# A change to a kernel

A Trainium2 kernel in Tile. Each change is traced through the code before it is run; then its result is given, and at the end why.

## The inputs

From the reference program:

~~~python
D_MODEL = 1024
BATCH = 1
SEQ = 256
DEPTH = 2
HEAD_DIM = 64
N_HEADS = 4
BRANCH_WIDTH = N_HEADS * HEAD_DIM
N_BRANCHES = 4
Q_BLOCK = 128
RMS_EPS = 1e-6
DSW_PATTERNS = ((128, 1), (512, 4), (2048, 16))
MLA_Q_RANK = 192
MLA_KV_RANK = 128
MLA_NOPE_DIM = 64
MLA_ROPE_DIM = 32
MLA_V_DIM = 64
ROPE_THETA = 10000.0
NSA_CMP_BLOCK = 32
NSA_CMP_STRIDE = 16
NSA_CMP_HIDDEN = 128
NSA_SEL_BLOCK = 64
NSA_TOP_N = 16
NSA_WINDOW = 512
NSA_KV_DIM = 64
NSA_FORCE_SCORE = 1e9
N_ALIBI_HEADS = 8
D_IN = sum(w for _, w in IN_SPLITS)
N_MIXERS = 2
N_ATTN_LAYERS = (DEPTH + 1) // 2
N_RWKV_LAYERS = DEPTH // 2
DA_HEADS = 8
DA_HEAD_DIM = D_MODEL // (2 * DA_HEADS)
DA_QBLOCK = 128
RMS_EPS_2 = 1e-5
RW_HEAD = 64
RW_HEADS = D_MODEL // RW_HEAD
RW_DECAY_LORA = max(32, int(round(1.8 * D_MODEL ** 0.5 / 32)) * 32)
RW_AAA_LORA = max(32, int(round(1.8 * D_MODEL ** 0.5 / 32)) * 32)
RW_MV_LORA = max(32, int(round(1.3 * D_MODEL ** 0.5 / 32)) * 32)
RW_GN_EPS = 64e-5
MOE_GROUPS = 4
def setup_inputs(seed=0):
    out = dict(first_inputs(seed))
    for name, value in second_inputs(seed + 1).items():
        if name != "x":
            out[name + "_2"] = value
    return out
def setup_inputs(seed=0):
    import zlib
    import numpy as np
    out = dict(_drawn_inputs(seed))
    spreads = {}
    factors = {'mla_q_norm': 7.563,
     'mla_kv_norm': 4.418,
     'nsa_b1': 8.0,
     'nsa_b2': 6.786,
     'b_merge': 8.0,
     'attn_subln_g_2': 6.259,
     'rw_w1_2': 8.0,
     'rw_w2_2': 8.0,
     'rw_a0_2': 5.66,
     'rw_k_k_2': 8.0,
     'rw_k_a_2': 7.034,
     'rw_lnx_g_2': 22.492,
     'rw_lnx_b_2': 24.318,
     'moe_rg_b_2': 8.0,
     'moe_re_b_2': 8.0}
    for name, (base, spread) in spreads.items():
        noise = np.random.default_rng([zlib.crc32(name.encode()), seed]).standard_normal(out[name].shape)
        drawn = base * np.exp(spread * noise) if base else spread * noise
        out[name] = __import__('jax').numpy.asarray(drawn.astype(out[name].dtype))
    for name, factor in factors.items():
        out[name] = (out[name] * factor).astype(out[name].dtype)
    return out
~~~

## The kernel

This version passes the check below. Parts that the changes do not touch are left out, as marked.

~~~python
import math
from contextlib import ExitStack
import numpy as np
import concourse.bass as bass
import concourse.tile as tile
from concourse import mybir
F32 = mybir.dt.float32
F32R = mybir.dt.float32r
I32 = mybir.dt.int32
AF = mybir.ActivationFunctionType
OP = mybir.AluOpType
AX = mybir.AxisListType
PSUM = bass.MemoryType.PSUM
D = 1024
# ... lines 15 to 33 left out
NAMES1 = ("aq", "ak", "cqs", "small", "cv", "av", "ga", "gb", "cq", "c4", "w1k", "w1v", "gc", *_mg(0),
          "dq", "dk", "dv", "gd", *_mg(1), *_mg(2), *_mg(3), *_four("wo"))
NAMES_A = ["q0", "k0", "v0", "v1", "q1", "k1", "q2", "k2", "v2", "v3", "q3", "k3", *_four("wo")]
NAMES_R = ("lw0", "lw1", *_four("v"), *_four("r"), "lg2", *_four("k"), *_four("wo"))
BASE_A = 2 * len(NAMES1)
BASE_R = BASE_A + len(NAMES_A)
def _block1_layer(inp, l):
# ... lines 41 to 47 left out
    unit = lambda *n: _kn(cat(*n)).reshape(128, 2048)
# ... lines 49 to 55 left out
    ch = {
        "aq": unit("a_q"), "ak": unit("a_k"), "cqs": unit("b_cq", "c_g", "b_kpe", z(D, 20)), "small": small,
        "cv": unit("c_vs", "c_vw", "b_ckv"), "av": unit("a_v"), "ga": unit("a_gate"), "gb": unit("b_gate"),
        "cq": unit("c_q"), "c4": unit("c_kc", "c_vc", "c_ks", "c_kw"), "gc": unit("c_gate"),
        "dq": unit("d_q"), "dk": unit("d_k"), "dv": unit("d_v"), "gd": unit("d_gate"),
# ... lines 61 to 63 left out
    for i in range(4):
        ch[f"br{i}"] = _kn(inp["w_branch"][l, i]).reshape(128, 2048)
        for j in range(4):
            ch[f"mg{i}{j}"] = un(inp["w_merge"][l, i], j)
        ch[f"wo{i}"] = un(inp["w_out"][l], i)
    ch = [ch[n] for n in NAMES1]
    vec = z(128, NV1)
    def put(name, a):
        vec[:a.shape[0], V1[name]:V1[name] + a.shape[1]] = a
    put("g", _col(inp["norm_g"][l]))
    put("bm", _col(inp["b_merge"][l].reshape(-1)))
    qn = inp["mla_q_norm"][l]
    put("qn", qn[:128, None])
    vec[:64, V1["qn"] + 1] = qn[128:]
    put("kvn", inp["mla_kv_norm"][l][:, None])
    put("b1", np.ascontiguousarray(inp["nsa_b1"][l].T))
    b2 = inp["nsa_b2"][l]
# ... lines 81 to 87 stand in the diff
DBG = None
def _tables():
    t = np.arange(S)
    slopes = (2.0 ** (-8.0 * (np.arange(8) + 1) / 8)).astype(np.float32)
    p = np.arange(128)[:, None]
    d = p + 128 - np.arange(256)[None, :]
    blocks, off = [], 0
    def add(name, a):
        nonlocal off
        a = np.ascontiguousarray(a, np.float32).reshape(128, -1)
        C1[name] = (off, a.shape[1])
        blocks.append(a)
        off += a.shape[1]
    add("ident", np.eye(128))
    causal = np.where(d >= 0, 0.0, NEG)
    m = (d <= 128) * 1.0 + (d % 4 == 0) + (d % 16 == 0)
    ok = (d >= 0) & (m > 0)
# ... lines 105 to 131 left out
ROWS = ("fng", "ln1_g0", "ln1_b0", "ln2_g0", "ln2_b0", "ln1_g1", "ln1_b1", "ln2_g1", "ln2_b1", "lnx_g", "lnx_b")
def _rwkv_layer(inp):
# ... lines 134 to 138 left out
    lw = np.concatenate([fl(g("w1")), fl(g("a1")), np.concatenate([g("w2"), g("a2")], axis=0), fl(g("g1")),
                         z(128, 768)], axis=1)
    ch = {"lw0": lw[:, :2048], "lw1": lw[:, 2048:],
          "lg2": np.concatenate([g2[:128], np.concatenate([g2[128:], z(96, D)])], axis=1)}
# ... lines 143 to 150 left out
def _tables3():
    blocks, off = [], 0
    def add(name, a):
# ... lines 154 to 156 left out
        blocks.append(a)
        off += a.shape[1]
    s, t = np.arange(128)[:, None] % 64, np.arange(64)[None, :]
    same = np.arange(128)[:, None] // 64 == np.arange(128)[None] // 64
# ... lines 161 to 176 left out
def _attn_layer(inp):
# ... lines 178 to 180 left out
    ws = {"q": w[:, :D], "k": w[:, D:2 * D], "v": w[:, 2 * D:]}
# ... lines 182 to 189 left out
def _tables2():
    blocks, off = [], 0
    def add(name, a):
# ... lines 193 to 195 left out
        blocks.append(a)
# ... lines 197 to 199 left out
    add("slot", np.broadcast_to(c - SHIFT, (128, 128)))
# ... lines 201 to 212 left out
def layout(inp):
# ... lines 214 to 216 left out
    for l in range(2):
        ch, vec = _block1_layer(inp, l)
        wd += ch
        v1.append(vec)
# ... lines 221 to 227 left out
    rows = {"fng": inp["final_norm_g"]}
    for l in range(2):
        for n in ("ln1_g", "ln1_b", "ln2_g", "ln2_b"):
            rows[f"{n}{l}"] = inp[n + "_2"][l]
    rows["lnx_g"], rows["lnx_b"] = inp["rw_lnx_g_2"][0], inp["rw_lnx_b_2"][0]
    for i, n in enumerate(COLS):
        vec2[:, 96 + 8 * i:104 + 8 * i] = _col(rows[n])
    out["rows"] = np.stack([rows[n] for n in ROWS])
# ... lines 236 to 239 left out
    for l in range(2):
        rw.append(_kn(np.concatenate([inp["moe_rg_w_2"][l], inp["moe_re_w_2"][l]], axis=1)).reshape(128, 288))
# ... lines 242 to 247 left out
    we = np.empty((2, 32, 6, 128, 2, D), np.float32)
    we[:, :, 0:4] = gu.reshape(2, 32, 4, 2, 128, D).transpose(0, 1, 2, 4, 3, 5)
    we[:, :, 4:6] = dn.reshape(2, 32, 2, 2, 128, D).transpose(0, 1, 2, 4, 3, 5)
    out["we"] = we.reshape(2, 32, 6, 128, 2048)
    out["x"] = np.ascontiguousarray(inp["x"].reshape(2, 128, D).transpose(1, 0, 2))
# ... lines 253 to 256 left out
class K:
    def __init__(self, ctx, tc, A):
        self.tc, self.nc, self.A = tc, tc.nc, A
# ... lines 260 to 262 left out
        self.ring = pool("ring", NR_A)
        self.res = pool("res", 1)
        self.ps = self.aff = None
        self.wb = WB
        nt = A["tab"].shape[1]
# ... lines 268 to 270 left out
    def dbg(self, name, ap):
        if DBG is None:
# ... lines 273 to 275 left out
        DBG.append("dbg_" + name)
# ... lines 277 to 280 left out
    def pst(self, shape, dtype, name, tag, bufs=None):
        tag = self.pstags.get(tag, tag)
        return self.ps.tile(shape, dtype, name=name, tag=tag, bufs=self.psbufs[tag])
    def use_psum(self, pool, bufs, tags={}):
# ... lines 285 to 287 left out
    def row(self, pool, name, tag="row", c=slice(0, D)):
        n = c.stop - c.start
        t = pool.tile([128, n], F32, name="row", tag=tag, bufs={"u": 1}.get(tag[0], 2))
        i = ROWS.index(name)
        self.nc.scalar.dma_start(t, self.A["rows"][i:i + 1, c].to_broadcast([128, n]))
        return t
    def col(self, name):
        i = 96 + 8 * COLS.index(name)
        return self.vec2[:, i:i + 8]
    def ln_stats(self, pool, u, n):
        nc = self.nc
        V = nc.vector
        st = pool.tile([128, 2, D // n, 6], F32, name="lnst", tag="lnst")
# ... lines 301 to 304 left out
        def end(x, final=None, late=False):
# ... lines 306 to 308 left out
            for t in range(2):
                if late:
                    for i in range(D // n):
# ... lines 312 to 319 left out
            for t in range(2):
                m, r_ = mv[:, t, 0:1], r[:, t:t + 1]
                for h in range(2):
                    c = slice(512 * h, 512 * h + 512)
                    o = x[:, t, c]
                    if final is None:
# ... lines 326 to 345 left out
    def turn(self, x, out, tag):
        nc = self.nc
        for k2 in range(4):
            ps = self.mm_ps(tag)
            for j in range(2):
                for t in range(2):
                    f = 128 * (2 * k2 + j)
                    nc.tensor.transpose(ps[:, j, 128 * t:128 * t + 128], x[:, t, f:f + 128], self.ident)
            for j in range(2):
                self.rescale(out(2 * k2 + j), ps[:, j], 2 * k2 + j, j)
    def rescale(self, out, src, kk, vector):
        nc = self.nc
        if self.aff is None:
            (nc.vector.tensor_copy if vector else nc.scalar.copy)(out, src)
            return
        g, b = (self.col(n)[:, kk:kk + 1] for n in self.aff)
        if vector:
# ... lines 363 to 372 stand in the diff
    def load(self, i):
        w = self.ring.tile([128, 2048], F32, name="w", tag="w")
        self.nc.sync.dma_start(w, self.A["wd"][i])
        return w
    def split(self, pool, src, n, tag, bufs, shape=None):
        nc = self.nc
        hi = pool.tile([128, n], F32R, name=tag + "h", tag=tag + "h", bufs=bufs)
        lo = pool.tile([128, n], F32R, name=tag + "l", tag=tag + "l", bufs=bufs)
        v = (lambda a: a) if shape is None else (lambda a: a.rearrange("p (k n) -> p k n", k=shape))
        nc.scalar.copy(v(hi), src)
        nc.vector.tensor_sub(v(lo), src, v(hi.bitcast(F32)))
        return hi, lo
    def parts_w(self, pool, w):
        return [lambda h=h: self.split(pool, w[:, 1024 * h:1024 * h + 1024], 1024, "w", self.wb) for h in range(2)]
    def units(self, seq):
        names, order, made = [n for n, _ in seq], [], {}
# ... lines 389 to 400 left out
        def unit(name):
            i = names.index(name)
            while name not in start:
                reach(len(order))
            p = start[name]
            reach(len(order))
            n = (start[names[i + 1]] if i + 1 < len(names) else len(order)) - p
            return (part(p + q) for q in range(n))
        return unit
# ... lines 410 to 415 left out
    def fm(self, ps, w, hT):
        hh, hl = hT
        for i, (wh, wl) in enumerate(w):
# ... lines 419 to 425 left out
    def tm(self, ps, w, hT):
        hh, hl = hT
        for i, (wh, wl) in enumerate(w):
# ... lines 429 to 444 left out
    def split_T(self, pool, src, g, name, bufs=1):
# ... lines 446 to 449 left out
        for k2 in range(4):
            ps = self.pst([128, 2, 256], F32, name="tp", tag="t")
            for j in range(2):
                k = 2 * k2 + j
                for t in range(2):
                    nc.tensor.transpose(ps[:, j, 128 * t:128 * t + 128], src[:, t, 128 * k:128 * k + 128], ident)
            for j in range(2):
                k = 2 * k2 + j
                if g is None:
# ... lines 459 to 465 left out
def softmax_unit(k, pool, sp, strip, gate, norm=True):
# ... lines 467 to 470 left out
    for i, (a, b) in enumerate(((0, 256), (256, 384))):
# ... lines 472 to 477 left out
    if gate is not None:
# ... lines 479 to 481 left out
    for i, (a, b) in enumerate(((0, 256), (256, 384))):
        nc.vector.tensor_scalar(p[:, a:b], p[:, a:b], st[:, 4 + i:5 + i], None, op0=OP.mult)
    return p, None
def transpose_p(k, pool, p, bufs=2):
# ... lines 486 to 503 left out
def block1_layer(k, P, l, x):
    nc, tc = k.nc, k.tc
    if True:
# ... lines 507 to 512 left out
        xs = P.tile([128, 2, D], F32, name="xs", tag="xs")
        for t in range(2):
            k.sumsq(xs[:, t, :], x[:, t, :], ss[:, t:t + 1])
        r = k.rstd(P, ss, D, 1e-6, 2)
# ... lines 517 to 519 left out
        ld = lambda n: k.load(len(NAMES1) * l + NAMES1.index(n))
# ... lines 521 to 532 left out
        for n in NAMES1:
            if n[:2] == "br":
                seq += mgs(int(n[2]))
            elif n[:2] not in ("mg", "sm", "w1"):
                seq.append(plain(n))
        unit = k.units(seq)
        def fm_unit(c, name, scale=None):
            ps = k.mm_ps()
            k.fm(ps, unit(c), hT)
            o = P.tile([128, 2, 256], F32, name=name, tag="fm", bufs=FMB)
            if scale is None:
# ... lines 544 to 547 left out
        def tm_unit(c):
            ps = k.mm_ps()
            k.tm(ps, unit(c), hT)
# ... lines 551 to 595 left out
        def gate(i):
            ps = k.mm_ps()
            k.fm(ps, unit("g" + "abcd"[i]), hT)
# ... lines 599 to 603 left out
            yh = P.tile([128, 2, 256], F32R, name=f"yh{i}", tag="yh", bufs=3)
            yl = P.tile([128, 2, 256], F32R, name=f"yl{i}", tag="yl", bufs=3)
            nc.scalar.copy(yh, y)
            nc.vector.tensor_sub(yl, y, yh.bitcast(F32))
            yT[i] = (yh, yl)
        def merge(i):
            for u4 in range(4):
                gp = k.mm_ps()
                mw = unit(f"mg{i}{u4}")
# ... lines 613 to 658 left out
        for t in range(2):
# ... lines 660 to 665 left out
            bc = lambda a: a[:, t, None, :].to_broadcast([128, 4, a.shape[-1]])
# ... lines 667 to 701 left out
        k.fm(kcp, unit("c4"), hT)
        w1 = [ld("w1k"), ld("w1v")]
        cks = P.tile([128, 2, 256], F32, name="cks", tag="fm", bufs=FMB)
        for w in range(2):
            src = kcp[64 * w:64 * w + 64, 1, :]
            nc.scalar.copy(cks[0:64, w, :], src)
            nc.vector.tensor_copy(cks[64:128, w, :], src)
# ... lines 709 to 711 left out
        for i in range(2):
            ir = slice(64 * i, 64 * i + 64)
            src = kcp[ir, 0, :].rearrange("p (n j s) -> p j n s", n=16, s=2)
            for s_ in range(2):
                orow = slice(64 * s_, 64 * s_ + 64)
                for a in range(2):
                    nc.vector.tensor_tensor(crh[orow, i, 8 * a:8 * a + 8, :], src[:, 0:8, a:a + 15, s_],
                                            pos[ir, i, 8 * a:8 * a + 8, s_, None].to_broadcast([64, 8, 15]), op=OP.add)
# ... lines 720 to 765 left out
        nc.vector.tensor_sub(flat(scb), cst[:, 0, :, None].to_broadcast([128, 8, 32]), flat(scb))
# ... lines 767 to 773 left out
        nc.vector.tensor_mul(flat(scb), flat(scb), cst[:, 0, :, None].to_broadcast([128, 8, 32]))
# ... lines 775 to 804 left out
        for h2 in range(2):
            de = P.tile([128, 2, 384], F32, name="de", tag="de", bufs=2)
            for h in (2 * h2, 2 * h2 + 1):
# ... lines 808 to 812 left out
                zps.append(zp)
# ... lines 814 to 829 left out
                at = P.tile([128, 384], F32, name="at", tag="pt", bufs=2)
# ... lines 831 to 845 left out
        for u4 in range(4):
            ps = k.mm_ps()
            k.tm(ps, unit(f"wo{u4}"), (mh, ml))
            q = slice(256 * u4, 256 * u4 + 256)
            nc.vector.scalar_tensor_tensor(x[:, :, q], ps, 0.5, x[:, :, q], op0=OP.mult, op1=OP.add)
def final_norm(k, P, x):
    nc = k.nc
    ss = P.tile([128, 2], F32, name="fss")
    xs = P.tile([128, D], F32, name="fjunk")
    for t in range(2):
        k.sumsq(xs, x[:, t, :], ss[:, t:t + 1])
    r = k.rstd(P, ss, D, 1e-6, 2)
    nc.scalar.activation(x[:, 0, :], x[:, 0, :], AF.Copy, scale=r[:, 0:1])
    nc.vector.tensor_scalar(x[:, 1, :], x[:, 1, :], r[:, 1:2], None, op0=OP.mult)
    k.aff = "fng"
ALPHA = 4.0 ** 0.25
def attn_layer(k, P, x):
# ... lines 863 to 865 left out
    nc.scalar.dma_start(causal, k.A["tab"][:, o:o + n])
    lam = P.tile([128, 4, 64], F32, name="lam")
    nc.scalar.dma_start(lam, k.A["lam"][0:1, :].to_broadcast([128, 256]).rearrange("p (a b) -> p a b", a=4))
# ... lines 869 to 879 left out
    xT = k.split_T(P, x, k.aff and k.col("fng"), "xT")
    if k.aff:
        g = k.row(P, "fng")
        for t in range(2):
            nc.gpsimd.tensor_mul(x[:, t], x[:, t], g)
    unit = k.units([(n, lambda n=n: k.parts_w(P, k.load(BASE_A + NAMES_A.index(n)))) for n in NAMES_A])
    ojunk = P.tile([128, 128], F32, name="ojunk")
    vs, outs = {}, []
    def out(i, o, ss):
        r = k.rstd(P, ss.rearrange("p t h -> p (t h)"), 128, 1e-5, 4).rearrange("p (t h) -> p t h", t=2)
        o4 = o.rearrange("p t (h e) -> p t h e", h=2)
        for t in range(2):
            nc.vector.tensor_mul(o4[:, t], o4[:, t], r[:, t, :, None].to_broadcast([128, 2, 128]))
        hi, lo = (a[:, 2 * i:2 * i + 2] for a in oT)
# ... lines 894 to 901 left out
        w = list(unit(f"wo{i}"))
# ... lines 903 to 912 left out
    for i in range(4):
        ps = k.mm_ps()
        k.fm(ps, unit(f"q{i}"), xT)
# ... lines 916 to 918 left out
        k.fm(ps, unit(f"k{i}"), xT)
        kk = P.tile([128, 2, 256], F32, name="kk", tag="fm", bufs=6)
        nc.scalar.copy(kk, ps)
        if i % 2 == 0:
            for h in range(2):
                ps = k.mm_ps()
                k.tm(ps, unit(f"v{i + h}"), xT)
# ... lines 926 to 931 left out
        outs.append((i, o, oss))
        for j in range(2):
            h = 2 * i + j
            pm = []
            for c in range(2):
# ... lines 937 to 939 left out
                if c == 1:
                    gt = nlam.to_broadcast([128, 2])
                pm.append(softmax_unit(k, P, sp, causal, gt, norm=(c == 0)))
            (p0, _), (p1, r1) = pm
            for s_, (a, b) in enumerate(((0, 256), (256, 384))):
# ... lines 945 to 955 left out
    oT = [P.tile([128, 8, 256], F32R, name="oT", tag="xT" + n) for n in "hl"]
    for a in outs:
        out(*a)
    end(x)
    k.aff = "ln1_g0", "ln1_b0"
def plan():
    big = list(range(NSTAT, NSTAT + NBIG))
    mid = list(range(NSTAT + NBIG, 32))
    groups = [[(r, 64) for r in range(NSTAT)]]
    while big or mid:
        if big and len(groups) % 2:
            groups.append([(mid.pop(0), 64), (mid.pop(0), 64), (big.pop(0), 128)])
        else:
            groups.append([(mid.pop(0), 64) for _ in range(min(4, len(mid)) - (len(mid) == 5))])
    return groups
class Moe:
    def __init__(self, k, P, l, x):
# ... lines 973 to 979 stand in the diff
            if n < n_:
# ... lines 981 to 989 stand in the diff
            self.w[r] = [self.unit(we[self.l, e, j]) for j in range(6)]
        else:
            self.w[r] = [self.unit(we[self.l, bass.ds(e, 1), j].rearrange("o p n -> (o p) n")) for j in range(6)]
    def tab(self, name):
        o, n = C2[name]
        return self.t2[:, o:o + n]
    def route(self):
        k, P, x, nc = self.k, self.P, self.x, self.k.nc
        tb = self.tab
        self.t2 = k.t2
        rw = k.rw[:, 288 * self.l:288 * self.l + 288]
        rb = k.rw[0:36, 576 + self.l:577 + self.l]
        ones = self.ones = P.tile([128, 128], F32, name="ones")
        nc.gpsimd.memset(ones, 1.0)
        one_r, before = (P.tile([128, 128], F32R, name=n) for n in ("oner", "bef"))
        nc.gpsimd.tensor_copy(one_r, ones)
        nc.gpsimd.tensor_copy(before, tb("before"))
        xT = P.tile([128, 8, 256], F32, name="xT", tag="xg", bufs=2)
        k.turn(x, lambda kk: xT[:, kk], "mm")
        for t in range(2):
            nc.scalar.copy(self.xh[:, t], x[:, t])
            nc.gpsimd.tensor_sub(self.xl[:, t], x[:, t], self.xh[:, t].bitcast(F32))
        lp = k.pst([128, 256], F32, name="lp", tag="mm")
# ... lines 1013 to 1019 stand in the diff
            nc.tensor.transpose(lg[:, t, :], lT[0:36, 128 * t:128 * t + 128], k.ident[0:36, 0:36])
        V = nc.vector
        sm = lambda name, *sh: P.tile([128, *sh], F32, name=name)
        bc = lambda a, n: a[:, :, None].to_broadcast([128, 2, n])
        wb = lambda name, n: tb(name)[:, None, :].to_broadcast([128, 2, n])
        def first(dst, e, mx, n, wname, tmp, tmx):
            V.tensor_tensor(tmp, e, bc(mx, n), op=OP.is_equal)
            V.tensor_mul(tmp, tmp, wb(wname, n))
            V.tensor_reduce(tmx, tmp, axis=AX.X, op=OP.max)
            V.tensor_tensor(dst, tmp, bc(tmx, n), op=OP.is_equal)
        st = sm("st", 12, 2)
        e4, t4, oh4 = sm("e4", 2, 4), sm("t4", 2, 4), sm("oh4", 2, 4)
        gl = lg[:, :, 0:4]
        V.tensor_reduce(st[:, 0], gl, axis=AX.X, op=OP.max)
        V.tensor_sub(e4, gl, bc(st[:, 0], 4))
        nc.scalar.activation(e4, e4, AF.Exp)
# ... lines 1036 to 1042 left out
        for t in range(2):
            V.tensor_mul(e32[:, t], lg[:, t, 4:36].rearrange("p (g e) -> p g e", g=4),
                         oh4[:, t, :, None].to_broadcast([128, 4, 8]))
# ... lines 1046 to 1064 left out
        M, G = P.tile([128, 2, 4, 8], F32R, name="M"), sm("G", 2, 4, 8)
        for t in range(2):
            o_ = oh4[:, t, :, None].to_broadcast([128, 4, 8])
            V.tensor_mul(M[:, t], o_, m8[:, t, None, :].to_broadcast([128, 4, 8]))
            V.tensor_mul(G[:, t], o_, oa[:, t, None, :].to_broadcast([128, 4, 8]))
# ... lines 1070 to 1078 left out
        cp = k.pst([128, 2, 32], F32, name="cp", tag="mm")
        for t in range(2):
            nc.tensor.matmul(cp[:, 0, :], one_r, fl(M, t), start=(t == 0), stop=(t == 1))
        for t in range(2):
            nc.tensor.matmul(cp[0:32, 1, 0:1], fl(Mf, t), ones[:, 0:1], start=(t == 0), stop=(t == 1))
        self.cnt = sm("cnt", 33)
        V.tensor_copy(self.cnt[:, 0:32], cp[:, 0, :])
        V.tensor_copy(self.cnt[0:32, 32:33], cp[0:32, 1, 0:1])
        self.Gf = G.rearrange("p t g e -> p t (g e)")
    def route2(self):
        k, P, nc = self.k, self.P, self.k.nc
        V, tb = nc.vector, self.tab
        ptp = k.pst([128, 2, 256], F32, name="ptp", tag="mm")
        for t in range(2):
            nc.tensor.transpose(ptp[0:32, 0, 128 * t:128 * t + 128], self.posm[:, t], k.ident)
            nc.tensor.transpose(ptp[0:32, 1, 128 * t:128 * t + 128], self.Gf[:, t], k.ident)
        q = P.tile([32, 2, 32], F32, name="rkt")
# ... lines 1096 to 1102 stand in the diff
        self.posR, self.GR = R[:, 0:2], R[:, 2:4]
    def rank(self, row, col, tmp, pm, n):
        k, P, nc = self.k, self.P, self.k.nc
        V, tb = nc.vector, self.tab
        c = P.tile([32, 1], F32, name="rko" + n)
        V.tensor_scalar(tmp, row, col, None, op0=OP.is_gt)
        V.tensor_reduce(c, tmp, axis=AX.X, op=OP.add)
        V.tensor_scalar(pm, tb("i32")[0:32], c, None, op0=OP.is_equal)
        op = k.pst([128, 32], F32, name="op", tag="mm")
        nc.tensor.matmul(op[0:32], tb("pe")[0:32], pm, start=True, stop=True)
        oi = P.tile([32, 32], I32, name="oi" + n)
        V.tensor_copy(oi, op[0:32])
        rp = k.pst([128, 4, 32], F32, name="rp", tag="mm")
        for t in range(2):
            nc.tensor.matmul(rp[:, t, :], self.pgT[0:32, 0, 128 * t:128 * t + 128], pm, start=True, stop=True)
            nc.tensor.matmul(rp[:, 2 + t, :], self.pgT[0:32, 1, 128 * t:128 * t + 128], pm, start=True, stop=True)
        R = P.tile([128, 4, 32], F32, name="pR" + n)
# ... lines 1120 to 1122 left out
        k, P, nc = self.k, self.P, self.k.nc
# ... lines 1124 to 1129 left out
        V.tensor_scalar(self.exc[:, 0:1], self.exc[:, 0:1], 0.0, None, op0=OP.max)
        ps = k.pst([128, 32], F32, name="exs", tag="mm")
        nc.tensor.matmul(ps[:, 0:1], self.ones[0:32], self.exc[:, 0:1], start=True, stop=True)
        self.mxi = P.tile([128, 1], I32, name="mxi")
        V.tensor_copy(self.mxi, ps[:, 0:1])
    def onehot(self, C, pos, dst):
        for t in range(2):
            self.k.nc.vector.tensor_scalar(dst[:, t], self.tab("slot")[:, 0:C], pos[:, t], None, op0=OP.is_equal)
    def slots(self, C, pos, G):
        k, P, nc = self.k, self.P, self.k.nc
        o = P.tile([128, 2, 128], F32, name="o2", tag="o2")
        for t in range(2):
            s = self.tab("slot")[:, None, 0:C].to_broadcast([128, 128 // C, C])
            nc.vector.tensor_scalar(o[:, t].rearrange("p (g c) -> p g c", c=C), s, pos[:, t], None, op0=OP.is_equal)
        ps = k.pst([128, 512], F32, name="oT", tag="mm")
        for t in range(2):
# ... lines 1146 to 1152 stand in the diff
        return oT, gs
    def gather(self, xg, oh, w):
        k, P, nc = self.k, self.P, self.k.nc
        for k2 in range(4):
            ps = k.mm_ps()
            for j in range(2):
                f = slice(128 * (2 * k2 + j), 128 * (2 * k2 + j) + 128)
                for t in range(2):
                    mv = oh[:, t, 0:w]
                    nc.tensor.matmul(ps[:, j, 0:w], self.xh[:, t, f], mv, start=(t == 0), stop=False)
                    nc.tensor.matmul(ps[:, j, 0:w], self.xl[:, t, f], mv, start=False, stop=(t == 1))
            for j in range(2):
                k.rescale(xg[:, 2 * k2 + j, 0:w], ps[:, j, 0:w], 2 * k2 + j, j)
            yield
    def xg_tile(self):
        return self.P.tile([128, 8, 256], F32, name="xg", tag="xg", bufs=2)
    def expert(self, C, xg, w, fill, before=lambda: None):
        k, P, nc = self.k, self.P, self.k.nc
        V = nc.vector
        n = 128 // C
        W = 512 // n
        ps = [k.pst([128, 512], F32, name="gu", tag="mm") for _ in range(2 if n == 1 else 1)]
        for kk in range(8):
            wk = w[kk // 2][:, 1024 * (kk % 2):1024 * (kk % 2) + 1024].rearrange("p (u n) -> p u n", u=2)
            st, sp = kk == 0, kk == 7
            if kk % 2 == 0:
                before()
            if n == 1:
                for u in range(2):
                    nc.tensor.matmul(ps[u], xg[:, kk, :], wk[:, u, :], start=st, stop=sp)
            else:
                for g in range(n):
# ... lines 1185 to 1191 stand in the diff
        fill(0)
# ... lines 1193 to 1199 stand in the diff
        for kk in range(4):
            st, sp = kk == 0, kk == 3
            wk = w[4 + kk // 2][:, 1024 * (kk % 2):1024 * (kk % 2) + 1024]
            if n == 1:
                for u in range(2):
                    nc.tensor.matmul(yp[u], aT[:, 128 * kk:128 * kk + 128], wk[:, 512 * u:512 * u + 512], start=st, stop=sp)
            else:
                g0, b0 = divmod(kk, 4 // n)
                s_ = aT[:, 128 * b0 + C * g0:128 * b0 + C * g0 + C]
                for g in range(n):
                    nc.tensor.matmul(yp[0][C * g:C * g + C, 0:2 * W], s_, wk[:, 2 * W * g:2 * W * g + 2 * W],
                                     start=st, stop=sp)
        return yp
    def scaled(self, y, gs):
# ... lines 1214 to 1221 stand in the diff
        return out
    def combine(self, oT, ys, first, last):
        nc = self.k.nc
        for u in range(2):
            (yh, yl), r = (ys[u], slice(0, 128)) if len(ys) == 2 else (ys[0], slice(64 * u, 64 * u + 64))
            for t in range(2):
                o = self.acc[t][u]
                tt = oT[r, 128 * t:128 * t + 128]
                nc.tensor.matmul(o, tt, yh[r], start=first, stop=False, skip_group_check=True)
                nc.tensor.matmul(o, tt, yl[r], start=False, stop=last, skip_group_check=True)
    def overflow(self):
        k, P, nc = self.k, self.P, self.k.nc
        V, tb = nc.vector, self.tab
        key, row = (P.tile([32, n], F32, name="ov" + str(n)) for n in (1, 64))
        V.scalar_tensor_tensor(key, self.exc[:, 0:1], 32.0, tb("natc")[0:32], op0=OP.mult, op1=OP.add)
        ps = k.pst([128, 32], F32, name="ovr", tag="mm")
        nc.tensor.matmul(ps[0:32], key.to_broadcast([32, 32]), k.ident[0:32, 0:32], start=True, stop=True)
        V.tensor_copy(row[:, 0:32], ps[0:32])
        pm = P.tile([32, 32], F32, name="ovp")
        R, oi = self.rank(row[:, 0:32], key, row[:, 32:64], pm, "o")
        cp = k.pst([128, 32], F32, name="ovc", tag="mm")
        nc.tensor.matmul(cp, self.exc[:, 1:2].to_broadcast([32, 128]), pm, start=True, stop=True)
        pos = P.tile([128, 2, 32], F32, name="ovs")
        V.tensor_sub(pos, R[:, 0:2], cp[:, None, :].to_broadcast([128, 2, 32]))
        for r in range(7):
# ... lines 1247 to 1249 left out
            for part in range(2 if r < 2 else 1):
                if part:
                    V.tensor_scalar(pos[:, :, r], pos[:, :, r], -128.0, None, op0=OP.add)
                oh = P.tile([128, 2, 256], F32R, name="oh", tag="oh", bufs=2)[:, :, 0:128]
                self.onehot(128, pos[:, :, r:r + 1], oh)
                oT, gs = self.slots(128, pos[:, :, r:r + 1], R[:, 2:4, r:r + 1])
# ... lines 1256 to 1259 left out
                self.combine(oT, self.scaled(y, gs), False, True)
    def run(self, out=None):
        k, P, x, nc, l = self.k, self.P, self.x, self.k.nc, self.l
        for r in range(NSTAT):
            self.load(r, r)
        self.xh = P.tile([128, 2, D], F32R, name="xh")
        self.xl = P.tile([128, 2, D], F32R, name="xl")
        self.route()
        self.acc = [[k.pst([128, 512], F32, name=f"acc{t}{u}", tag=f"acc{t}{u}") for u in range(2)] for t in range(2)]
        groups = plan()
        got = {}
        def prep(i):
            oh = P.tile([128, 2, 256], F32R, name="oh", tag="oh", bufs=2)
            xg = self.xg_tile()
            w = 0
            for r, C in groups[i]:
                pos = self.posm if r < NSTAT else self.posR
                self.onehot(C, pos[:, :, r:r + 1], oh[:, :, w:w + C])
                got[r] = xg[:, :, w:w + C]
                w += C
            yield from self.gather(xg, oh, w)
# ... lines 1281 to 1287 stand in the diff
            if n < len(seq) and seq[n][1] in got:
                r = seq[n][1]
                pos = self.posm if r < NSTAT else self.posR
                metas[n] = self.slots(seq[n][2], pos[:, :, r:r + 1], (self.Gf if r < NSTAT else self.GR)[:, :, r:r + 1])
        meta(0)
        nxt = iter(())
        with k.tc.manual_schedule(engines={mybir.EngineType.PE}):
            for n, (i, r, C) in enumerate(seq):
                if r >= NSTAT:
# ... lines 1297 to 1302 stand in the diff
                def fill(j):
                    if j == 0:
                        while pend:
                            pend.pop(0)()
                        for _ in range(1 if len(groups[i]) == 4 else 2):
                            next(nxt, None)
                        if n == 4:
                            self.excess()
                    else:
                        if last:
                            for _ in nxt:
                                pass
                            if i + 2 == len(groups):
                                pend.append(lambda: k.skip(self.acc, x, False))
                        meta(n + 1)
                y = self.expert(C, got[r], self.w[r], fill, lambda: next(pre, None))
                oT, gs = metas[n]
                ys = self.scaled(y, gs)
                pend.append(lambda oT=oT, ys=ys, n=n: self.combine(oT, ys, n == 0, n == len(seq) - 1))
            pend.pop()()
        mxv = nc.values_load(self.mxi[0:1, 0:1], min_val=0, max_val=512,
                             skip_runtime_bounds_check_because="there are 512 assignments")
# ... lines 1325 to 1331 stand in the diff
def weave(tile, ks, finish, out, kTs, oT, make):
    now, live, done = 0.0, [], set()
    n = dict(t=0, k=0, f=0, o=0)
    def start(rank, kind, f):
        live.append([rank, kind, n[kind], f(n[kind]), now, 0])
        n[kind] += 1
    while n["o"] < 4 or live:
        kinds = [g[1] for g in live]
        if n["k"] < 4 and "k" not in kinds and 2 * n["k"] - KAHEAD < n["t"]:
            start(100 + n["k"], "k", ks)
        if n["t"] < 8 and n["t"] // 2 in kTs and kinds.count("t") < NLIVE and \
                all(g[5] >= NFRONT for g in live if g[1] == "t"):
            start(10 * n["t"], "t", tile)
        if len(kTs) == 4 and not oT:
            oT.extend(make(i) for i in "hl")
        if oT and n["f"] < 4 and "f" not in kinds and {("t", 2 * n["f"]), ("t", 2 * n["f"] + 1)} <= done:
            start(20 * n["f"] + 15, "f", finish)
# ... lines 1349 to 1359 left out
            live.remove(g)
            done.add((g[1], g[2]))
def rwkv_layer(k, P, x, then):
    nc = k.nc
    chain = ExitStack()
    Q = chain.enter_context(k.tc.tile_pool(name="chain", bufs=1))
    V, T, ACT, G = nc.vector, nc.tensor, nc.scalar, nc.gpsimd
    t3 = P.tile([128, k.A["tab3"].shape[1]], F32, name="t3")
    ACT.dma_start(t3, k.A["tab3"])
    def tb(name):
        o, n = C3[name]
        return t3[:, o:o + n]
    vec = k.vec2
    v2 = lambda name, j, i=0: vec[:, V2[name] + 8 * i + j:V2[name] + 8 * i + j + 1]
    hw0 = P.tile([128, 16], F32, name="hw0")
    V.tensor_scalar(hw0, vec[:, V2["w0"]:V2["w0"] + 16], 0.5, None, op0=OP.mult)
    ld = lambda n: k.load(BASE_R + NAMES_R.index(n))
# ... lines 1377 to 1383 stand in the diff
        V.tensor_scalar(xx[:, q, 0:1], xT[h][:, :, 0:1], -1.0, None, op0=OP.mult)
        (G if h == 2 else V).tensor_sub(xx[:, q, 1:256], xT[h][:, :, 0:255], xT[h][:, :, 1:256])
    def mix(i, out_tag):
        m = P.tile([128, 8, 256], F32, name="mix", tag=out_tag)
        for kk in range(8):
            V.scalar_tensor_tensor(m[:, kk, :], xx[:, kk, :], v2("mu", kk, i), xT[kk // 2][:, kk % 2, :], op0=OP.mult, op1=OP.add)
        return m
    def mix_split(i, swap=False):
        hi = P.tile([128, 8, 256], F32R, name="mh", tag="hTh")
        lo = P.tile([128, 8, 256], F32R, name="ml", tag="hTl")
        for kk in range(8):
            m = P.tile([128, 256], F32, name="mx", tag="mx", bufs=2)
            V.scalar_tensor_tensor(m, xx[:, kk, :], v2("mu", kk, i), xT[kk // 2][:, kk % 2, :], op0=OP.mult, op1=OP.add)
            if swap:
                d = lambda a: a[:, kk, :].rearrange("p (t e n) -> p t e n", t=2, e=2)
                s4 = m.rearrange("p (t e n) -> p t e n", t=2, e=2)
                for e in range(2):
# ... lines 1401 to 1413 left out
    G.memset(hid, 0.0)
# ... lines 1415 to 1430 left out
    UV = [P.tile([128, D], F32, name=f"uv{c}") for c in range(4)]
    xv = mix_split(2, swap=True)
    for u4 in range(4):
        ps = k.mm_ps("f")
        k.tm(ps, unit(f"v{u4}"), xv)
# ... lines 1436 to 1441 left out
    for u4 in range(4):
        ps = k.mm_ps("f")
        k.fm(ps, unit(f"r{u4}"), xr)
# ... lines 1445 to 1448 left out
    ysw = P.tile([128, 2, D], F32, name="ysw", tag="xx")
# ... lines 1450 to 1453 left out
    def tile(j):
# ... lines 1455 to 1477 left out
        G.tensor_tensor(nv, nv, k.nhalf[:, 0:4], op=OP.pow)
# ... lines 1479 to 1511 left out
        G.tensor_mul(b4(ar)[:, :, 1:3, :], q4(Rr), d4[:, :, :, 1:65])
        V.scalar_tensor_tensor(av, kn, -1.0, av, op0=OP.mult, op1=OP.mult)
        V.tensor_mul(b4(bk)[:, :, 0::3, :], q4(av), q4(di))
        G.tensor_mul(b4(bk)[:, :, 1:3, :], q4(kp), q4(di))
        at = Tt("lw_", [128, 256])
# ... lines 1517 to 1531 left out
        G.memset(bz, 0.0)
# ... lines 1533 to 1538 left out
        for h in range(2):
# ... lines 1540 to 1547 left out
            bc = lambda m, n: tb(m)[:, None, None, :].to_broadcast([128, 2, n, 64])
            V.tensor_mul(AD[:, u2].rearrange("p t (e n) -> p t e n", e=2), g4[:, :, 0::3],
                         tb("strict").rearrange("p (e n) -> p e n", e=2)[:, None].to_broadcast([128, 2, 2, 64]))
# ... lines 1551 to 1561 left out
        dup = lambda m: tb(m)[:, None, None, :].to_broadcast([128, 4, 2, 64])
        w2 = lambda a: a.rearrange("p u (e n) -> p u e n", e=2)
        G.tensor_mul(w2(pn[:, 0]), w2(AD), dup("jt1"))
        V.tensor_mul(pn[:, 1], Lm, tb("j1")[:, None, :].to_broadcast([128, 4, 128]))
        yield 0.0, 2.0
        for i in range(2):
            V.tensor_add(pn[:, i], pn[:, i], k.ident[:, None, :].to_broadcast([128, 4, 128]))
        yield 0.0, 0.6
        for m in (2, 4, 8, 16, 32):
# ... lines 1571 to 1574 left out
            V.tensor_mul(w2(zz), w2(pz), dup(f"j{m}"))
            yield 0.9, 0.7
            pds = []
            for i in ((1, 0) if m < 32 else (0,)):
                pd = k.pst([128, 4, 128], F32, name="pd", tag=zt)
                pds.append((i, pd))
# ... lines 1581 to 1601 left out
        for c in range(4):
# ... lines 1603 to 1618 left out
            if c < 3:
                T.matmul(sp, BK[:, c, :], UV[c][:, f], start=False, stop=True, skip_group_check=True)
                Sn = Q.tile([128, 128], F32, name="S", tag="S", bufs=4)
                G.memset(Sn, 0.0)
                for h in range(2):
                    hs = slice(64 * h, 64 * h + 64)
                    dl = dx[hs, c, 64:65]
                    if S is None:
                        V.tensor_scalar(Sn[hs, hs], sp[hs, hs], dl, None, op0=OP.mult)
                    else:
                        sd = Q.tile([128, 64], F32, name="sd", tag="sd", bufs=2)
                        G.tensor_scalar(sd[hs], S[hs, hs], dl, None, op0=OP.mult)
# ... lines 1631 to 1633 left out
    def finish(u4):
# ... lines 1635 to 1639 left out
        lg, lb = k.row(P, "lnx_g", c=c), k.row(P, "lnx_b", c=c)
# ... lines 1641 to 1643 left out
        for t in range(2):
            V.tensor_sub(y[:, t], y[:, t], s3(0)[:, t, :, None].to_broadcast([128, 4, 64]))
# ... lines 1646 to 1650 left out
        G.tensor_tensor(st[:, 2], st[:, 1], k.nhalf[:, 0:8], op=OP.pow)
        yield 0.0, 3.0
        for t in range(2):
            for e in range(2):
                eo = slice(64 * (1 - e), 64 * (1 - e) + 64)
                G.tensor_mul(tmp[eo, t], UV[2 * t + e][eo, c].rearrange("p (h n) -> p h n", h=4),
                             srk[eo, t, 4 * u4:4 * u4 + 4, None].to_broadcast([64, 4, 64]))
            tf = tmp[:, t].rearrange("p h n -> p (h n)")
            G.tensor_add(tf, tf, lb)
        yield 0.0, 2.0
        for t in range(2):
            yf, tf = ysw[:, t, c], tmp[:, t].rearrange("p h n -> p (h n)")
            V.tensor_mul(y[:, t], y[:, t], s3(2)[:, t, :, None].to_broadcast([128, 4, 64]))
# ... lines 1664 to 1666 left out
        for jj in range(2):
# ... lines 1668 to 1672 left out
            T.matmul(gp, g2[0:32, D + 128 * j:D + 128 * j + 128], gh[0:32, 1], start=False, stop=True)
# ... lines 1674 to 1680 left out
            ACT.copy(oT[0][:, j, :], m)
            V.tensor_sub(oT[1][:, j, :], m, oT[0][:, j, :].bitcast(F32))
    kTs = {}
    def ks(u4):
        w = unit(f"k{u4}")
        ps = k.mm_ps("mm")
        hh, hl = xk
        for i, (wh, wl) in enumerate(w):
# ... lines 1689 to 1700 left out
    def out(u4):
# ... lines 1702 to 1704 left out
        w = list(unit(f"wo{u4}"))
        for i, t, h in [(i, t, h) for i in range(2) for t in range(2) for h in range(2)] if u4 < 3 else \
                [(i, t, h) for t in range(2) for h in range(2) for i in range(2)]:
            kk, c, f = 2 * u4 + i, slice(128 * t, 128 * t + 128), slice(512 * h, 512 * h + 512)
            k.mm3(acc[t][h], (oT[0][:, kk, c], oT[1][:, kk, c]), (w[i][0][:, f], w[i][1][:, f]), False, kk == 7)
            yield 0.65, 0.0
    oT = []
    weave(tile, ks, finish, out, kTs, oT, lambda i: P.tile([128, 8, 256], F32R, name="oT" + i, tag="hT" + i))
# ... lines 1713 to 1716 left out
    k.aff = "ln1_g1", "ln1_b1"
# ... lines 1718 to 1720 left out
def program(tc, A, out, start="l0", stop="out"):
    with ExitStack() as ctx:
        k = K(ctx, tc, A)
        nc = k.nc
        x = k.res.tile([128, 2, D], F32, name="x", tag="x")
        nc.sync.dma_start(x, A["x"])
        order = ["l0", "l1", "fin", "attn", "moe0", "rwkv", "moe1"]
        run = order[order.index(start):]
        if stop in order:
            run = run[:run.index(stop) + 1]
        idn = k.cst.tile([128, 128], F32, name="idn")
        nc.scalar.dma_start(idn, A["tab"][:, 0:128])
# ... lines 1733 to 1735 left out
        if "moe0" in run or "moe1" in run:
            k.t2 = k.cst.tile([128, A["tab2"].shape[1]], F32, name="t2")
            nc.scalar.dma_start(k.t2, A["tab2"])
            k.rw = k.cst.tile([128, 578], F32, name="rw")
            nc.scalar.dma_start(k.rw, A["rw"])
        k.vec2 = k.cst.tile([128, A["vec2"].shape[1]], F32, name="vec2")
        nc.scalar.dma_start(k.vec2, A["vec2"])
        with tc.tile_pool(name="psA", bufs=1, space=PSUM) as ps:
            k.use_psum(ps, PS_A)
            if "l0" in run or "l1" in run:
                with tc.tile_pool(name="b1c", bufs=1) as c1, tc.tile_pool(name="b1", bufs=1) as P:
                    k.tabt = c1.tile([128, A["tab"].shape[1]], F32, name="tab")
                    nc.sync.dma_start(k.tabt, A["tab"])
                    k.vec1 = c1.tile([128, 2 * NV1], F32, name="vec1")
                    nc.sync.dma_start(k.vec1, A["vec1"])
# ... lines 1751 to 1753 left out
            if "fin" in run:
                with tc.tile_pool(name="fin", bufs=1) as P:
                    final_norm(k, P, x)
            ring2 = ctx.enter_context(ExitStack())
            def open_ring2():
                k.ring2 = ring2.enter_context(tc.tile_pool(name="ring2", bufs=1, side="right", reuse_waits="tile"))
            if "attn" in run:
                open_ring2()
                with tc.tile_pool(name="attn", bufs=1) as P:
                    attn_layer(k, P, x)
            elif "moe0" in run:
                open_ring2()
        for l in range(2):
            if l == 1 and "rwkv" in run:
                with tc.tile_pool(name="psR", bufs=1, space=PSUM) as ps, tc.tile_pool(name="rwkv", bufs=1) as P:
                    k.use_psum(ps, PS_R, {"t": "mm"})
                    k.wb = WB_R
                    rwkv_layer(k, P, x, open_ring2 if "moe1" in run else lambda: None)
            elif l == 1 and "moe1" in run:
                open_ring2()
            if f"moe{l}" in run:
                with tc.tile_pool(name=f"psM{l}", bufs=1, space=PSUM) as ps, tc.tile_pool(name=f"moe{l}", bufs=1) as P:
                    k.use_psum(ps, PS_M, {"t": "mm"})
                    Moe(k, P, l, x).run(out if l == 1 and stop == "out" else None)
# ... lines 1778 to 1784 stand in the diff
    from concourse.bass_utils import run_bass_kernel_spmd
    arrays = layout(inputs)
    nc = bacc.Bacc("TRN2", target_bir_lowering=False, num_devices=1)
    aps = {n: nc.dram_tensor("in_" + n, a.shape, mybir.dt.from_np(a.dtype), kind="ExternalInput").ap()
           for n, a in arrays.items()}
    out = nc.dram_tensor("out", (S, D), F32, kind="ExternalOutput").ap()
    with tile.TileContext(nc) as tc:
        program(tc, aps, out.rearrange("(t p) d -> p t d", t=2))
    r = run_bass_kernel_spmd(nc, [{"in_" + n: a for n, a in arrays.items()}], core_ids=[0])
    return r.results[0]["out"].reshape(1, S, D)
~~~

## The check

Each version is built for the chip and then run in the instruction-level simulator with its race detector on. The run must end, and the outputs must be finite and agree with the reference within bounds. A version can fail by a data race, a semaphore race, a deadlock, NaN or inf, wrong values, a read of memory that it has not written, or a refusal by the build. The simulator fills memory that was never written with NaN and refuses most reads of bytes that still belong to an earlier tile. Tile gives a tile its slot at its first write; tiles of one tag take their slots in the order in which the code first writes them, while other ready work may be reordered; a deadlock over slots is found when the kernel is built.

## Change 1, to the kernel above

~~~diff
--- before.py
+++ after.py
@@ -81,7 +81,7 @@
     put("b2", np.concatenate([b2, b2], axis=1).T)
     put("pos", np.tile(inp["nsa_pos"][l].transpose(2, 0, 1).reshape(64, 64), (2, 1)))
     return ch, vec
-NR_A, NR_B, NR_C = 6, (7, 7), (2, 2)
+NR_A, NR_B, NR_C = 6, (7, 7), (4, 4)
 WB, WB_R = 3, 2
 C1 = {}
 FMB = 7
@@ -363,10 +363,10 @@
             nc.vector.tensor_scalar(out, src, g, b, op0=OP.mult, op1=OP.add)
         else:
             nc.scalar.activation(out, src, AF.Identity, scale=g, bias=b)
-    def affine(self, pool, x, tags, engine):
+    def affine(self, x, rows, engine):
         if self.aff is None:
             return
-        g, b = (self.row(pool, n, tag=t) for n, t in zip(self.aff, tags))
+        g, b = rows(self.aff)
         for t in range(2):
             engine.tensor_mul(x[:, t], x[:, t], g)
             engine.tensor_add(x[:, t], x[:, t], b)
@@ -973,7 +973,7 @@
         self.k, self.P, self.l, self.x = k, P, l, x
         self.nload = 0
         self.w = {}
-    def unit(self, src):
+    def slot(self):
         k, n = self.k, self.nload % (NR_A + NR_B[self.l] + NR_C[self.l])
         self.nload += 1
         for pool, tag, n_ in ((k.ring2, "w2", NR_B[self.l]), (k.ring, "w", NR_A), (self.P, "w3", NR_C[self.l])):
@@ -981,9 +981,18 @@
                 break
             n -= n_
         n = n_
-        w = pool.tile([128, 2048], F32, name="w", tag=tag, bufs=n)
-        k.nc.sync.dma_start(w, src)
+        return pool.tile([128, 2048], F32, name="w", tag=tag, bufs=n)
+    def unit(self, src):
+        w = self.slot()
+        self.k.nc.sync.dma_start(w, src)
         return w
+    def rows(self, names):
+        w, out = self.slot(), []
+        for i, n in enumerate(names):
+            j = ROWS.index(n)
+            out.append(w[:, D * i:D * i + D])
+            self.k.nc.sync.dma_start(out[-1], self.k.A["rows"][j:j + 1].to_broadcast([128, D]))
+        return out
     def load(self, r, e):
         we = self.k.A["we"]
         if isinstance(e, int):
@@ -1013,7 +1022,7 @@
         rw3 = rw.rearrange("p (k n) -> p k n", k=8)
         for kk in range(8):
             nc.tensor.matmul(lp[0:36], rw3[:, kk, :], xT[:, kk, :], start=(kk == 0), stop=(kk == 7))
-        lT = P.tile([128, 256], F32, name="lT")
+        lT = P.tile([128, 512], F32, name="lT", tag="a")[:, 0:256]
         nc.vector.tensor_scalar(lT[0:36], lp[0:36], rb, None, op0=OP.add)
         lg = k.pst([128, 2, 36], F32, name="lg", tag="mm")
         for t in range(2):
@@ -1096,7 +1105,7 @@
         c = P.tile([32, 1], F32, name="rkc")
         V.scalar_tensor_tensor(q[:, 0], self.cnt[0:32, 0:32], 32.0, tb("bonr")[0:32], op0=OP.mult, op1=OP.add)
         V.scalar_tensor_tensor(c, self.cnt[0:32, 32:33], 32.0, tb("bonc")[0:32], op0=OP.mult, op1=OP.add)
-        self.pgT = P.tile([128, 2, 256], F32, name="pgT")
+        self.pgT = P.tile([128, 512], F32, name="pgT", tag="aT").rearrange("p (a n) -> p a n", a=2)
         V.tensor_copy(self.pgT[0:32], ptp[0:32])
         self.pm = P.tile([32, 32], F32, name="pm")
         R, self.ordi = self.rank(q[:, 0], c, q[:, 1], self.pm, "s")
@@ -1146,7 +1155,7 @@
             nc.tensor.transpose(ps[:, 128 * t:128 * t + 128], o[:, t], k.ident)
         for t in range(2):
             nc.tensor.matmul(ps[:, 256:257], o[:, t], G[:, t], start=(t == 0), stop=(t == 1), skip_group_check=True)
-        oT = P.tile([128, 256], F32R, name="ohT", tag="ohT", bufs=3)
+        oT = P.tile([128, 256], F32R, name="ohT", tag="ohT", bufs=2)
         nc.scalar.copy(oT, ps[:, 0:256])
         gs = P.tile([128, 1], F32, name="gs", tag="gs", bufs=3)
         nc.vector.tensor_copy(gs, ps[:, 256:257])
@@ -1185,7 +1194,7 @@
                     nc.tensor.matmul(ps[0][C * g:C * g + C, 0:2 * W].rearrange("p (u n) -> p u n", u=2), xg[:, kk, :],
                                      wk[:, :, W * g:W * g + W], start=st, stop=sp)
         hg, hu = (ps[0], ps[1]) if n == 1 else (ps[0][:, 0:W], ps[0][:, W:2 * W])
-        a = P.tile([128, 512], F32, name="a", tag="a", bufs=2)[:, 0:W]
+        a = P.tile([128, 512], F32, name="a", tag="a", bufs=1)[:, 0:W]
         nc.scalar.activation(a, hg, AF.Tanh, scale=0.5)
         V.scalar_tensor_tensor(a, a, 1.0, hg, op0=OP.add, op1=OP.mult)
         V.scalar_tensor_tensor(a, a, 0.5, hu, op0=OP.mult, op1=OP.mult)
@@ -1193,7 +1202,7 @@
         tp = k.pst([128, 512], F32, name="aTp", tag="mm")
         for b in range(4 // n):
             nc.tensor.transpose(tp[:, 128 * b:128 * b + 128], a[:, 128 * b:128 * b + 128], k.ident)
-        aT = P.tile([128, 512], F32, name="aT", tag="aT", bufs=2)
+        aT = P.tile([128, 512], F32, name="aT", tag="aT", bufs=1)
         nc.scalar.copy(aT[:, 0:W], tp[:, 0:W])
         fill(1)
         yp = [k.pst([128, 512], F32, name="yp", tag="mm") for _ in range(2 if n == 1 else 1)]
@@ -1214,8 +1223,8 @@
         k, P, nc = self.k, self.P, self.k.nc
         out = []
         for p in y:
-            yh = P.tile([128, 512], F32R, name="yh", tag="yh", bufs=2)
-            yl = P.tile([128, 512], F32R, name="yl", tag="yl", bufs=2)
+            yh = P.tile([128, 512], F32R, name="yh", tag="yh", bufs=1)
+            yl = P.tile([128, 512], F32R, name="yl", tag="yl", bufs=1)
             nc.scalar.activation(yh, p, AF.Copy, scale=gs)
             nc.vector.scalar_tensor_tensor(yl, p, gs, yh.bitcast(F32), op0=OP.mult, op1=OP.subtract)
             out.append((yh, yl))
@@ -1281,7 +1290,6 @@
         pre = prep(0)
         next(pre)
         self.route2()
-        k.affine(P, x, ("yr", "yr"), nc.gpsimd)
         seq = [(i, r, C) for i, g in enumerate(groups) for r, C in g]
         metas, pend = {}, []
         def meta(n):
@@ -1297,6 +1305,8 @@
                     e = nc.values_load(self.ordi[0:1, r:r + 1], engines=[mybir.EngineType.SP], min_val=0, max_val=31,
                                        skip_runtime_bounds_check_because="an order of 32 experts holds 0 to 31")
                     self.load(r, e)
+                if n == 20:
+                    k.affine(x, self.rows, nc.gpsimd)
                 first, last = r == groups[i][0][0], r == groups[i][-1][0]
                 if first and i + 1 < len(groups):
                     nxt = prep(i + 1)
@@ -1325,7 +1335,7 @@
         with k.tc.If(mxv > 0):
             self.overflow()
         if out is not None:
-            g, b = (k.row(P, f"ln2_{n}{l}", tag="yr") for n in "gb")
+            g, b = self.rows((f"ln2_g{l}", f"ln2_b{l}"))
         stats, end = k.ln_stats(P, self.acc, 512)
         end(x, out and (g, b, out), True)
         k.aff = f"ln2_g{l}", f"ln2_b{l}"
@@ -1377,7 +1387,7 @@
     unit = k.units([(n, lambda n=n: k.parts_w(P, ld(n))) for n in NAMES_R if n[0] != "l"])
     xT = [Q.tile([128, 2, 256], F32, name=f"xT{h}", tag="Gr" if h < NCH else "BK", bufs=NCH) for h in range(4)]
     k.turn(x, lambda kk: xT[kk // 2][:, kk % 2], "f")
-    k.affine(P, x, ("uv0", "uv1"), G)
+    k.affine(x, lambda names: [k.row(P, n, tag="uv" + i) for n, i in zip(names, "01")], G)
     xx = P.tile([128, 8, 256], F32, name="xx", tag="xx")
     for h in range(4):
         q = slice(2 * h, 2 * h + 2)
@@ -1778,7 +1788,7 @@
                 ring2.close()
         if stop != "out":
             with tc.tile_pool(name="end", bufs=1) as P:
-                k.affine(P, x, ("row", "row"), nc.vector)
+                k.affine(x, lambda names: [k.row(P, n) for n in names], nc.vector)
             nc.sync.dma_start(out, x)
 def kernel(**inputs):
     import concourse.bacc as bacc
~~~

### Trace

1. Hunks in order.
- `NR_C` goes (2, 2) to (4, 4): tag "w3" in the moe pool, and the modulus of `nload` (15 to 17).
- `affine` takes a `rows` callable instead of pool and tags.
- `unit` is split into `slot` and `unit`. New `rows` puts two 1024-wide halves into one weight slot.
- `lT` moves to tag "a", sliced 0:256. `pgT` moves to tag "aT", viewed as 2 by 256.
- "ohT" goes 3 to 2; "a", "aT", "yh" and "yl" go 2 to 1.
- The `k.affine` call leaves the place after `route2` and goes to `n == 20` in the expert loop.
- The last layer's g and b come from `self.rows`. The rwkv and end callers pass lambdas.

2. Does the moe pool grow? Added per partition: 2 × 8192 = 16384 bytes for "w3". Removed: "yr" 2 × 4096, `lT` 1024, `pgT` 2048, one "ohT" 1024, one "a" 2048, one "aT" 2048, one "yh" and one "yl" 4096. That is 20480 bytes. The pool shrinks by 4096, so space is no objection.

3. Slot selection. With layer widths 7, 6, 4 the order is "w2" for 0 to 6, "w" for 7 to 12, "w3" for 13 to 16. Load 0 gives "w2", load 7 gives "w" with bufs 6, load 13 gives "w3" with bufs 4, and load 17 gives "w2" again. `slot` reassigns `n = n_` after the break as before, so every tag has one constant bufs value.

4. The `rows` slot at `n == 20`. Experts 0 to 20 make 21 × 6 = 126 loads, so rows is load 126; 126 % 17 = 7 gives tag "w". Seventeen loads back is load 109, a unit of expert 18 (108 to 113), whose matmuls come before expert 20. The rows tile is read only by `engine.tensor_mul(x[:, t], x[:, t], g)` and the add on GpSimd, all in SBUF. Loads for expert 21 start at 127. No loop of waits appears here.

5. Is x scaled in time? `k.skip(self.acc, x, False)` is queued on the last expert of the group with `i + 2 == len(groups)`. `plan` ends with a group of at most four, so that expert is at about n = 27 or later, after 20. Other readers of x, namely `k.turn(x, ...)` and the copies into `xh` and `xl`, stand in `route` and took the unscaled x before too. `rescale` still uses `self.aff` in `gather`. The values stay the same.

6. The broadcast halves. Each `out` entry is `[128, 1024]`, and the source is row j broadcast to 128 partitions. `affine` unpacks `g, b = rows(self.aff)`; `self.aff` is a pair of names before either MoE ("ln1_g0", "ln1_b0" or "ln1_g1", "ln1_b1"). The lambda for rwkv gives tags "uv0" and "uv1", the same as before. Legal.

7. `lT` under tag "a". It is written by `tensor_scalar(lT[0:36], ...)` and read by the transposes into `lg`, all in `route`. The first `a` of an expert comes later. Pool bufs is 1 and `a` states bufs=1. That lifetime ends before the next tile starts, so the sharing holds.

8. `pgT` under tag "aT". The write is `V.tensor_copy(self.pgT[0:32], ptp[0:32])` in `route2`. Who reads it? `rank` does: `nc.tensor.matmul(rp[:, t, :], self.pgT[0:32, 0, ...], pm, ...)`, and the same with plane 1. `rank` has two callers. The first is in `route2`, with "s". The second is in `overflow`: `R, oi = self.rank(row[:, 0:32], key, row[:, 32:64], pm, "o")`. That one reads the `self.pgT` of `route2`; no printed line assigns it again.

9. Follow the one "aT" slot. `route2` makes `pgT` take it. Expert n = 0 then makes `aT = P.tile(..., tag="aT", bufs=1)`, and its first write is `nc.scalar.copy(aT[:, 0:W], tp[:, 0:W])`. That write needs `pgT` released, and a tile is released after all of its accessors. These include the four matmuls of `rank(..., "o")` in `overflow`, under `with k.tc.If(mxv > 0)`. The branch is traced at build whatever the data, so the inputs cannot remove the reads.

10. Can those reads come before expert 0's copy? `overflow` follows the loop. PE order in the loop is fixed by `manual_schedule`, and the If is scheduled as one unit. Its body also adds into `self.acc` with `first=False`, after the loop's combines, starting with expert 0's `first` matmul. Expert 0's combine needs `yp`, which needs `aT`. So `aT` waits for `pgT`, `pgT` waits for the If, and the If waits for expert 0. The cycle closes at the first expert of the first MoE, in both layers alike.

11. "yh" and "yl" with one buffer. For C = 128, `scaled` makes two yh tiles. The second waits for the first's readers, which include the `u = 0` matmuls of `combine`. In PE order these precede the `u = 1` ones, which alone need the second. `yp[1]` keeps its bank into the next expert's `fill(0)`. The next expert is a C = 64 one with a single gu bank, so three "mm" tiles would suffice if one gather tile is live; `PS_M` is left out. No certain fault here, only a longer hold.

12. "ohT" with two buffers: `metas[n+1]` is made in `fill(1)` of n, after `pend` with n-1's combine was emptied in `fill(0)`. Live are n and n+1, which is two. That fits. In `overflow` each oT is consumed before the next.

13. Weighing. The row move, ring widths, space and the other shared tags hold. The `pgT` lifetime reaches past its slot's reuse on every schedule, since `rank` in `overflow` reads it. The forecast is a slot deadlock reported at build. Had the builder let the reuse through, the overflow read would be of another tile's bytes, which is the lesser possibility.

Verdict before the run: it deadlocks (chance of passing: 4 in 100).

### Result

The version deadlocked.

~~~text
DeadlockException: Deadlock detected!
Tile w_8263 (needed by I-8264, InstDMACopy from kernel.py::987) is waiting for a slot of tag 'w' (without tag= or offset=, a tile's tag is its name) of pool 'ring' (bufs=6); all of that tag's slots are held by w_7723, w_7725, w_7727, w_7729, w_7731, w_7733.
Tile oh_8598 (needed by I-8600, InstTensorScalarPtr from kernel.py::1146) is waiting for a slot of tag 'oh' (without tag= or offset=, a tile's tag is its name) of pool 'moe0' (bufs=2); all of that tag's slots are held by oh_8001, oh_8304.
Tile aT_8023 (needed by I-8024, InstTensorCopy from kernel.py::1206) is waiting for a slot of tag 'aT' (without tag= or offset=, a tile's tag is its name) of pool 'moe0' (bufs=1); all of that tag's slots are held by pgT_7915.
Tile o2_8165 (needed by I-8166, InstTensorScalarPtr from kernel.py::1152) is waiting for a slot of tag 'o2' (without tag= or offset=, a tile's tag is its name) of pool 'moe0' (bufs=1); all of that tag's slots are held by o2_8095.
Tile w_7751 (needed by I-7752, InstDMACopy from kernel.py::987) is waiting for a slot of tag 'w2' of pool 'ring2' (bufs=7); all of that tag's slots are held by w_7717, w_7719, w_7721, w_7743, w_7745, w_7747, w_7749.
If the tiles on a line above must be live at the same time, raise bufs= for their tag or give some of them another tag.
  line 1801, in kernel: with tile.TileContext(nc) as tc:
~~~

## Trying a fix

Steps 8 to 10 found it: aT_8023, for the copy I-8024 at line 1206, waits for the single 'aT' slot in pool 'moe0', held by pgT_7915. The slip is the new `tag="aT"`; `pgT` needs a slot that no expert reuses.

~~~diff
--- before.py
+++ after.py
@@ -1106,5 +1106,5 @@
         V.scalar_tensor_tensor(q[:, 0], self.cnt[0:32, 0:32], 32.0, tb("bonr")[0:32], op0=OP.mult, op1=OP.add)
         V.scalar_tensor_tensor(c, self.cnt[0:32, 32:33], 32.0, tb("bonc")[0:32], op0=OP.mult, op1=OP.add)
-        self.pgT = P.tile([128, 512], F32, name="pgT", tag="aT").rearrange("p (a n) -> p a n", a=2)
+        self.pgT = P.tile([128, 2, 256], F32, name="pgT")
         V.tensor_copy(self.pgT[0:32], ptp[0:32])
         self.pm = P.tile([32, 32], F32, name="pm")
~~~

`pgT` now has a slot under its own name, so expert 0's `aT` waits for nothing in `overflow`. This gives back 2048 of the 4096 bytes saved, leaving the pool 2048 bytes smaller than before the change. A fault hidden so far could lie in the single "yh" and "yl" buffers, which hold `yp[1]` into the next expert; the "mm" count in `PS_M` is left out. Three such tiles should suffice, so a pass is likely. Chance of passing: 87 in 100.

The patched version passed the check.

The run confirms that the cycle was the only fault that the check finds; the patched version was not run on a chip. The patch cures the fault, giving up the `pgT` sharing and its 2048 bytes. Leaving "aT" at two buffers would cost the same, `pgT` keeping one slot; no run tried it. "Three such tiles should suffice" rests on the left-out `PS_M` and is not counted by the pass.

## Why change 1 failed

A slot passes to the next tile of its tag only when every reader of its holder is done, and readers inside an If count at build whatever the data. Before the change `pgT` stood under its own name, with a slot that no other printed tile asks for, so its late readers in `overflow` held up nothing in the expert loop.

On a chip. The build stops while the instructions are being ordered, so no program exists and nothing reaches a chip.

The trace in hindsight. Steps 8 to 10 decided it and hold: the second caller of `rank`, then the single "aT" slot, then the If behind expert 0. For step 10's "both layers alike" there is no run, since the message names only 'moe0'.

Step 11 rested on the left-out `PS_M` and guessed that three "mm" tiles would suffice. The patched version keeps one buffer for "yh", "yl", "a" and "aT" and two for "ohT", and it passes, so the longer hold brought no fault in the check. The count of three tiles stays open. The pass also agrees with steps 7 and 12, the space and the affine at `n == 20`, though no run tested any of these alone.

To carry over. When a long-lived tile is moved under the tag of a per-iteration tile, list every reader of it through helper methods and conditional blocks. If any reader can run only after work of the loop that itself needs that tag, and the tag has one buffer, the loop's first write can never get the slot.
